# A change to a kernel

A Trainium2 kernel in raw Bass. Each change is traced through the code before it is run; then its result is given, and at the end why.

## The inputs

From the reference program:

~~~python
D_MODEL = 2048
BATCH = 1
SEQ = 256
DEPTH = 1
GRID_W = 64
CTX_LEN = 256
N_MIXERS = 2
S5_GROUP = 16
S5_GROUPS = D_MODEL // S5_GROUP
S5_STATE = 64
S5_DT_MIN = 0.001
S5_DT_MAX = 0.1
HG_HEADS = 16
HG_DK = D_MODEL // HG_HEADS
HG_DV = D_MODEL // HG_HEADS
HG_CHUNK = 32
MLP_HIDDEN = 4 * D_MODEL
NORM_EPS = 1e-6
DEPTH_2 = 2
CONV_DIM = D_MODEL // 2
CONV_GROUPS = 8
CONV_GROUP_DIM = CONV_DIM // CONV_GROUPS
CONV_WIDTH = 31
CONV_PAD = (CONV_WIDTH - 1) // 2
SGU_DIM = D_MODEL // 2
SGU_HEADS = 8
SGU_HEAD_DIM = SGU_DIM // SGU_HEADS
CHUNK = 128
IN_DIM = 2 * CONV_DIM + 2 * SGU_DIM
MIX_DIM = CONV_DIM + SGU_DIM
FNET_GROUPS = 8
FNET_GROUP_DIM = D_MODEL // FNET_GROUPS
D_FF = ((8 * D_MODEL + 3 * 256 - 1) // (3 * 256)) * 256
N_EVEN = (DEPTH_2 + 1) // 2
N_ODD = DEPTH_2 // 2
RMS_EPS = 1e-6
LN_EPS = 1e-5
_first_inputs = second_inputs
_narrow_inputs = second_inputs
_drawn_inputs = setup_inputs
def setup_inputs(seed=0):
    out = dict(first_inputs(seed))
    for name, value in second_inputs(seed + 1).items():
        if name != "x":
            out[name + "_2"] = value
    return out
def setup_inputs(seed=0):
    import zlib
    import numpy as np
    out = dict(_drawn_inputs(seed))
    spreads = {}
    factors = {}
    for name, (base, spread) in spreads.items():
        noise = np.random.default_rng([zlib.crc32(name.encode()), seed]).standard_normal(out[name].shape)
        drawn = base * np.exp(spread * noise) if base else spread * noise
        out[name] = __import__('jax').numpy.asarray(drawn.astype(out[name].dtype))
    for name, factor in factors.items():
        out[name] = (out[name] * factor).astype(out[name].dtype)
    return out
~~~

## The kernel

This version passes the check below. Parts that the changes do not touch are left out, as marked.

~~~python
from contextlib import ExitStack
import numpy as np
import concourse.bass as bass
from concourse import mybir
F32 = mybir.dt.float32
F32R = mybir.dt.float32r
I32 = mybir.dt.int32
ALU = mybir.AluOpType
ACT = mybir.ActivationFunctionType
AX = mybir.AxisListType
P = 128
D = 2048
KT = D // P
TOK = 256
L = 8
NCH = TOK // L
# ... lines 17 to 19 left out
NCB = KT * CB
POW = L + 1
UK, UN = 4, 512
SLOTS = 4
NT = UN // P
EPS = 1e-6
# ... lines 26 to 37 left out
def s5_consts():
    sel_g = np.zeros((P, 2, P // 2), np.float32)
    sel_c = np.zeros((P, 2, P // 2), np.float32)
    for g in range(P):
        sel_g[g, g % 2, g // 2] = 1.0
    for r in range(P):
        g, h = divmod(r, GRP)
        sel_c[r, g % 2, (g // 2) * GRP + h] = 1.0
    eye = np.tile(np.eye(GRP, dtype=np.float32), (GT, 1))
    eye_c = np.tile(np.eye(NCH, dtype=np.float32), (P // NCH, 1))
    group = np.repeat(np.eye(GT, dtype=np.float32), GRP, axis=0)
    spread = np.tile(np.eye(GRP, dtype=np.float32), (GT, L))
    return np.concatenate([sel_g.reshape(P, P), sel_c.reshape(P, P), eye, eye_c, group, spread], axis=1)
class Chain:
    def __init__(self, eng, sem, base=0):
        self.eng, self.sem, self.n, self.base = eng, sem, 0, base
    def __call__(self, ins):
        self.n += 1
        return ins.then_inc(self.sem, 1)
    def settle(self, but=0):
        self.eng.wait_ge(self.sem, self.base + (self.n - but))
def two_layer_kernel(nc, a, out):
    ctx = ExitStack()
    with ctx:
        def sem(name):
            return ctx.enter_context(nc.semaphore(name))
        size_of = {F32: 4, F32R: 4, I32: 4}
        class Region:
            def __init__(self, start, end):
                self.at, self.end = start, end
            def __call__(self, name, shape, dt=F32):
                n = size_of[dt] * int(np.prod(shape[1:]))
                t = nc.alloc_sbuf_tensor_at(name, shape, dt, offset=self.at)
                self.at += (n + 31) // 32 * 32
                assert self.at <= self.end, (name, self.at - self.end)
                return t
        KB = 1024
        whole = Region((nc.sbuf_base + 63) // 64 * 64, nc.sbuf_usable_end)
        raw = whole("raw", [P, SLOTS, UK, UN])
        xin_at = whole.at
        xin = whole("xin", [P, KT, 2 * TOK], F32R)
        consts = whole("consts", [P, 2 * P])
        ident, ones = consts[:, 0:P], consts[:, P:2 * P]
# ... lines 81 to 86 stand in the diff
                        ("mix_g", 32), ("ffn_g", 32), ("final_g", 16), ("fnet_b", 16), ("dw_b", 8),
                        ("cln_g", 8), ("cln_b", 8), ("sln_g", 8), ("sln_b", 8), ("dw_w", 248)]:
            cols[name] = at
            at += n
        assert at == 4 * P
        s5 = Region(work_at, whole.end)
# ... lines 93 to 95 left out
        ab = s5("ab", [P, 4, NCB, L])
        xc = s5("xc", [64, L, P])
        xt = s5("xt", [64, GT, L, GRP])
        cond = s5("cond", [P, KT, 63])
# ... lines 100 to 111 left out
        u = [s5(f"u{i}", [P, GT, 2 * NCH]) for i in range(2)]
        bd = s5("bd", [P, CB, 2, 2, GRP])
        pt_at = s5.at
        pt = [s5(f"pt{i}", [P, 2, CB, 2 * NCH]) for i in range(2)]
        mz_at = s5.at
        mz = s5("mz", [P, 2, CB, 2 * NCH])
        mz_end = s5.at
        turned = Region(mz_at, mz_end)("turned", [P, 2, CB, NCH])
        r8 = s5("r8", [P, CB, 2 * NCH])
        st = s5("st", [P, 2, CB, NCH])
# ... lines 122 to 126 left out
        adarow = s5("adarow", [P, UN])
# ... lines 128 to 135 left out
        sel_g, sel_c = s5c[:, 0:P], s5c[:, P:2 * P]
        eye, eye_c = s5c[:, 256:272], s5c[:, 272:304]
        group, spread = s5c[:, 304:312], s5c[:, 312:440]
        braw = Region(cpow_at, craw_at)("braw", [P, 2, 2, NST * GRP])
        lpa = Region(ew_at, rw_at)("lpa", [P, 2, NCB, POW])
        prow = Region(rows_at, cpow_at)
        prows = prow("prows", [P, 5, P])
        arow = prow("arow", [P, 3, P])
        ldt = prow("ldt", [P, 2])
        crow = prow("crow", [2 * KT, P])
# ... lines 146 to 152 stand in the diff
        hid_at = gm.at
        hid = gm("hid", [P, KT, 2 * TOK], F32R)
        y_at = gm.at
        y = gm("y", [P, KT, TOK])
        xr = gm("xr", [P, KT, TOK])
# ... lines 158 to 161 left out
        x_rows = Region(hid_at, y_at)("x_rows", [P, 2, D])
        z = Region(hid_at, y_at)("z", [P, 2 * KT, TOK])
        hf = Region(hid_at, y_at)("hf", [P, KT, TOK])
        out_rows = Region(hid_at + 16 * KB, y_at)("out_rows", [P, 4, D // 2])
        sq_x = Region(xin_at, xin_at + 32 * KB)("sq_x", [P, KT, TOK])
        QZ = 8 * KB
        wsr = Region(hid_at + QZ, hid_at + QZ + 4 * KB)("wsr", [P, 8, P])
        wst = Region(hid_at + QZ + 4 * KB, hid_at + 2 * QZ)("wst", [P, 8, P])
        vt = Region(hid_at + 3 * QZ, y_at)("vt", [P, 2, 8, P])
# ... lines 171 to 173 left out
        conv_in = Region(y_at, y_at + 16 * KB)("conv_in", [P, 8, pad_w])
        conv_sq = Region(y_at, y_at + QZ)("conv_sq", [P, 8, TOK])
        sgub = Region(y_at + 15 * KB, y_at + 16 * KB)("sgub", [8, P])
        dft = Region(y_at, y_at + 16 * KB)("dft", [P, 3, 2, TOK])
        acc = ctx.enter_context(nc.psum_tensor("acc", [P, 8, 512], F32))
# ... lines 179 to 184 stand in the diff
                  a["s5_c_im"][0].rearrange("d (k g) h p -> k (g h) d p", g=GT)]
        b_view = [a["s5_b_re"][0].rearrange("d g p h -> g d (p h)"), a["s5_b_im"][0].rearrange("d g p h -> g d (p h)")]
        def rows(v):
            return v.rearrange("(r p) -> r p", p=P)
        par_src = [rows(a["b_mod"][0][2 * D:6 * D]), rows(a["norm_mix_post"][0]), rows(a["norm_mlp_pre"][0]),
# ... lines 190 to 198 left out
            while done < n:
                k = min(n - done, P - at % P)
                par_dma.append((at // P, at % P, k, v[done:done + k, :]))
                at += k
                done += k
# ... lines 204 to 210 stand in the diff
        cond_silu, cond_tr, cond_ready = sem("cond_silu"), sem("cond_tr"), sem("cond_ready")
        cond_zero = sem("cond_zero")
        par_tr, par_sb = sem("par_tr"), sem("par_sb")
        ldt_wide, a_tr = sem("ldt_wide"), sem("a_tr")
        b_sel, b_sb = sem("b_sel"), sem("b_sb")
        angle_ready, sin_ready = sem("angle_ready"), sem("sin_ready")
        cof_ready, lp_ready, tables_ready = sem("cof_ready"), sem("lp_ready"), sem("tables_ready")
        prep, dve_step, mod_step, pool_prep, pool_step = (
            sem(n) for n in ("prep", "dve_step", "mod_step", "pool_prep", "pool_step"))
        mod_raw, mod_sb, mod_tr, mod_t = sem("mod_raw"), sem("mod_sb"), sem("mod_tr"), sem("mod_t")
        x_tile, c_tile, xt_scaled = sem("x_tile"), sem("c_tile"), sem("xt_scaled")
        u_tr, u_sb = sem("u_tr"), sem("u_sb")
        v_done, s_done, y_done = sem("v_done"), sem("s_done"), sem("y_done")
        y_gelu, zt_zero, z_tr, z_hi, z_lo = (sem(n) for n in ("y_gelu", "zt_zero", "z_tr", "z_hi", "z_lo"))
        c_sel, c_sb, cpow_done = sem("c_sel"), sem("c_sb"), sem("cpow_done")
        k_done, r_sb, r_out, t_in = sem("k_done"), sem("r_sb"), sem("r_out"), sem("t_in")
        lpp_sb, bpow_done, e_tr, e_sb = sem("lpp_sb"), sem("bpow_done"), sem("e_tr"), sem("e_sb")
        bd_zero, bd_sb, r8_zero, r8_sb, phase_done = (
            sem(n) for n in ("bd_zero", "bd_sb", "r8_zero", "r8_sb", "phase_done"))
# ... lines 230 to 232 left out
        REST = FF % (KT * P) // UN
# ... lines 234 to 256 left out
        (hi_ready, lo_ready, pe_unit, x_turned, folded, gate_act, h_ready, hid_hi, hid_ready, y_added, y_zero, x_rows_in,
# ... lines 258 to 262 left out
         out_done) = (sem(n) for n in """
# ... lines 264 to 276 left out
        SEAMS = [
            Seam(0, MLP[1], lambda k: coef[:, k:k + 1], lambda k: coef[:, KT + k:KT + k + 1],
                 lambda k: ada[:, KT + k:KT + k + 1], hf, True),
# ... lines 280 to 285 left out
        def GEMM_SP(sp):
            def unit(u, slot, src, k, col, early=None):
                if early is not None and early < SLOTS:
                    sp.wait_ge(ada_unit, ADA_UNITS - SLOTS + early + 1)
                else:
                    sp.wait_ge(lo_ready, u - (SLOTS - 1))
                sp.dma_start(raw[:, slot, :, :], src[:, ds(k * UK, UK), ds(col, UN)]).then_inc(raw_ready[slot], 16)
            def block_(u, src, col, k0=0):
                for k in range(4):
                    unit(u + k, k, src, k0 + k, col)
            for k in range(4):
                unit(k, k, w_glu, k, 0, early=k)
            block_(4, w_glu, D)
            sp.wait_ge(z_lo, KT)
            sp.wait_ge(ada_done, 1)
            for t in range(2):
                sp.dma_start(x_rows[:, t, :], x2[t * P:(t + 1) * P, :]).then_inc(x_rows_in, 16)
            def glu(i):
                block_(8 * i, w_glu, i * UN)
                block_(8 * i + 4, w_glu, i * UN + D)
            with sp.Fori(1, 4) as i:
                glu(i)
            with sp.Fori(0, MLP_PARTS) as q:
                with sp.Fori(0, 4) as i:
                    block_(32 * q + (4 * i + MLP[0]), w_in, q * (4 * UN) + i * UN)
                with sp.Fori(0, 4) as i:
                    block_(32 * q + (4 * i + (MLP[0] + 16)), w_out, i * UN, q * 4)
            with sp.Fori(0, 2) as i:
                block_(8 * i + AB_IN[0], w_ab_in, i * UN)
                block_(8 * i + (AB_IN[0] + 4), w_ab_in, i * UN + D // 2)
            with sp.Fori(0, 4) as i:
                block_(4 * i + (AB_IN[0] + 16), w_ab_in, i * UN + D)
# ... lines 318 to 321 left out
            with sp.Fori(0, 4) as i:
                block_(4 * i + AB_OUT[0], w_ab_out, i * UN)
            def ffn(l, base):
                with sp.Fori(0, FULL) as q:
                    with sp.Fori(0, 4) as i:
                        block_(48 * q + (8 * i + base), w_gate[l], q * (4 * UN) + i * UN)
                        block_(48 * q + (8 * i + (base + 4)), w_up[l], q * (4 * UN) + i * UN)
                    with sp.Fori(0, 4) as i:
                        block_(48 * q + (4 * i + (base + 32)), w_down[l], i * UN, q * 4)
                b2 = base + 48 * FULL
                with sp.Fori(0, REST) as i:
                    block_(8 * i + b2, w_gate[l], i * UN + FULL * 4 * UN)
                    block_(8 * i + (b2 + 4), w_up[l], i * UN + FULL * 4 * UN)
                b3 = b2 + 8 * REST
                for v in range(4 * REST):
                    unit(b3 + v, v % SLOTS, w_down[l], 4 * FULL + v % REST, v // REST * UN)
# ... lines 338 to 341 left out
            with sp.Fori(1, 4) as i:
                block_(4 * i + FNET[0], w_fnet, i * UN)
            ffn(1, FFN1[0])
            for t in range(4):
                dh, th = divmod(t, 2)
                sp.wait_ge(final_sb, t + 1)
                sp.dma_start(out[0, th * P:(th + 1) * P, dh * (D // 2):(dh + 1) * (D // 2)],
                             out_rows[:, t, :]).then_inc(out_done, 16)
            sp.wait_ge(out_done, 64)
        def GEMM_PE(pe):
            def block_(u, blk, half, operand, ready=None, units=4, slot0=0, between=None):
# ... lines 353 to 356 left out
                for k in range(units):
                    slot = (slot0 + k) % SLOTS
# ... lines 359 to 361 left out
                    for q in range(UK):
                        for n in range(NT):
                            w = slice(q * UN + n * P, q * UN + (n + 1) * P)
                            bank, kt = ps[4 * half + n], UK * k + q
                            pe.matmul(bank, w_hi[:, slot, w], operand[:, kt, :], start=(kt == 0), stop=False)
                            ins = pe.matmul(bank[:, 0:TOK], w_lo[:, slot, w], operand[:, kt, 0:TOK],
                                            start=False, stop=(kt == UK * units - 1))
# ... lines 369 to 455 left out
            def ffn(base, x0, hid0):
# ... lines 457 to 471 left out
                for n in range(4):
                    block_(u2 + REST * n, b2 + n, n % 2, hid, hid_from(hid0 + 4 * FULL), REST, REST * n % SLOTS)
# ... lines 474 to 518 left out
            for t in range(4):
                dh, th = divmod(t, 2)
# ... lines 521 to 524 left out
        def first_high_parts(act, slots):
            for slot in slots:
                act.wait_ge(raw_ready[slot], 16 * (ADA_UNITS // SLOTS + 1))
                act.activation(w_hi[:, slot, :], raw[:, slot, :, :].rearrange("p k n -> p (k n)"), ACT.Copy).then_inc(hi_ready, 1)
        def first_low_parts(dve, slots):
            for slot in slots:
                dve.wait_ge(hi_ready, slot + 1)
                dve.tensor_tensor(w_lo[:, slot, :], raw[:, slot, :, :].rearrange("p k n -> p (k n)"),
                                  w_hi[:, slot, :].bitcast(F32), ALU.subtract).then_inc(lo_ready, 1)
        def GEMM_ACT(act):
            def split_unit(u, slot, dma, early=False):
                act.wait_ge(raw_ready[slot], dma)
                if not early:
                    act.wait_ge(pe_unit, u - (SLOTS - 1))
                act.activation(w_hi[:, slot, :], raw[:, slot, :, :].rearrange("p k n -> p (k n)"), ACT.Copy).then_inc(hi_ready, 1)
            ADA_DMA = ADA_UNITS // SLOTS
            def split(grp, early=False, slots=range(SLOTS)):
                for slot in slots:
                    split_unit(4 * grp + slot, slot, 16 * grp + 16 * (ADA_DMA + 1), early)
            def seam(s):
                if s.post:
                    for c in range(NCK):
                        act.wait_ge(y_added, (Y_MLP, Y_FFN0)[s.n] - NCK + c + 1)
                        act.activation(s.sq[:, CH * c:CH * (c + 1), :], y[:, CH * c:CH * (c + 1), :], ACT.Square).then_inc(y_sq, 1)
                    act.wait_ge(y_ms, s.n + 1)
                    act.activation(rs[:, 0, :], rs[:, 0, :], ACT.Sqrt).then_inc(y_root, 1)
                for c in range(NCK):
                    act.wait_ge(x_new, NCK * s.n + c + 1)
                    act.activation(s.sq[:, CH * c:CH * (c + 1), :], xr[:, CH * c:CH * (c + 1), :], ACT.Square).then_inc(x_sq, 1)
# ... lines 554 to 564 left out
            def hidden(n, chunk, half):
                act.wait_ge(h_ready, n + 1)
                act.activation(hid[:, ds(CH * chunk, CH) if not isinstance(chunk, int) else slice(CH * chunk, CH * (chunk + 1)), 0:TOK],
                               tmp[:, half], ACT.Copy).then_inc(hid_hi, 1)
# ... lines 569 to 612 left out
            for half in range(2):
                split(G + 1 + 2 * half)
                split(G + 2 + 2 * half)
                act.wait_ge(folded, AB_IN[1] + 2 * half + 2)
                gate = z[:, 8 + 4 * half:12 + 4 * half, :]
# ... lines 618 to 629 left out
            act.activation(conv_sq[:, :, :], z[:, 0:8, :], ACT.Square).then_inc(conv_sqd, 1)
            act.wait_ge(v_centred, 1)
            act.activation(tmp[:, :, :, :].rearrange("p a b t -> p (a b) t"), z[:, 24:32, :], ACT.Square).then_inc(v_sqd, 1)
# ... lines 633 to 669 left out
        def GEMM_DVE(dve):
            MUL, ADD, SUB = ALU.mult, ALU.add, ALU.subtract
            def split(grp, slots=range(SLOTS)):
                for slot in slots:
                    dve.wait_ge(hi_ready, 4 * grp + (slot + 1))
                    dve.tensor_tensor(w_lo[:, slot, :], raw[:, slot, :, :].rearrange("p k n -> p (k n)"),
                                      w_hi[:, slot, :].bitcast(F32), SUB).then_inc(lo_ready, 1)
            def fold(units_done, half, dst, done=None):
                dve.wait_ge(pe_unit, units_done)
                dve.tensor_reduce(dst, acc[:, 4 * half:4 * half + 4, :].rearrange("p a (t b) -> p a b t", t=2),
# ... lines 680 to 689 left out
            def seam(s):
                n = s.n
                if s.post:
                    dve.wait_ge(y_sum, n + 1)
                    rsqrt(n + 1, ps[0][:, 0:TOK], 0, y_ms, y_root, y_rs, D, EPS)
# ... lines 695 to 701 left out
                rsqrt(n + 1, ps[1][:, 0:TOK], 1, x_ms, x_root, x_rs, D, EPS)
# ... lines 703 to 710 left out
            def hidden(n, c, half):
                dve.wait_ge(hid_hi, n + 1)
                rest(hid, tmp[:, half], chunk(c), hid_ready)
            def add_to_y(units, blk, half, c, n, hidden_before):
                dve.wait_ge(hid_ready, hidden_before)
                dve.wait_ge(y_added, n)
                fold(units, half, tmp[:, half])
                dve.wait_ge(folded, blk + 1)
                dve.tensor_tensor(y[:, chunk(c), :], y[:, chunk(c), :], tmp[:, half], ADD).then_inc(y_added, 1)
            def ffn(base, s, hid0, gate0, y0, zeros):
# ... lines 721 to 746 left out
                ahead = SLOTS
                for c in range(4):
                    upto = REST * (c + 2) if c < 3 else REST * 4
                    for v in range(ahead, min(upto, REST * 4)):
                        split(g2 + v // SLOTS, [v % SLOTS])
# ... lines 752 to 758 left out
            dve.tensor_tensor(coef[:, 0:KT], ada[:, 0:KT], par[:, cols["mix_post"]:cols["mix_post"] + KT], MUL).then_inc(y_added, 1)
            dve.tensor_tensor(coef[:, 2 * KT:3 * KT], ada[:, 3 * KT:4 * KT], par[:, cols["mlp_post"]:cols["mlp_post"] + KT], MUL).then_inc(hid_ready, 1)
            dve.scalar_tensor_tensor(coef[:, KT:2 * KT], ada[:, 2 * KT:3 * KT], 1.0, par[:, cols["mlp_pre"]:cols["mlp_pre"] + KT],
# ... lines 762 to 793 left out
            def convolve(tiles, first, last):
                if first == 0:
# ... lines 796 to 798 left out
                    first = 1
                before = (4 - CONV_POOL) * W_CONV if tiles[0] > CONV_POOL else 0
                with dve.Fori(first, last) as w:
                    for n, k in enumerate(tiles):
# ... lines 803 to 892 left out
        def GEMM_POOL(pool):
# ... lines 894 to 913 left out
                        pool.wait_ge(conv_mul, step + 1 - CONV_POOL)
                        pool.tensor_tensor(z[:, k, :], z[:, k, :], conv_tmp[:, step % 2, :], ALU.add).then_inc(conv_pool, 1)
                    step += 1
            pool.wait_ge(xin_ready, X_MIX + NCK)
            pool.memset(yflat, 0.0).then_inc(y_zero, 1)
# ... lines 919 to 934 stand in the diff
            for n, v in enumerate([a["s5_a_re"], a["s5_a_im"]]):
                sp.dma_start(arow[:, n, :], v[0].rearrange("d (q s) p -> (d q) (s p)", s=2)).then_inc(lam_in, 16)
            sp.dma_start(ldt[:, :], a["s5_log_dt"][0].rearrange("d (q s) -> (d q) s", s=2)).then_inc(lam_in, 16)
            sp.dma_start(crow[0:KT, :], rows(a["c_ctx"])).then_inc(crow_in, 16)
            sp.dma_start(crow[KT:2 * KT, :], rows(a["c"][0])).then_inc(crow_in, 16)
# ... lines 940 to 948 stand in the diff
            def load_x(n):
                for s in range(2):
                    sp.dma_start(xc[s * NCH:(s + 1) * NCH, :, :], xch[s][:, :, n * P:(n + 1) * P]).then_inc(x_tile, 16)
            def toeplitz(n, b):
                sp.wait_ge(r_sb, n + 1)
                sp.dma_start(r_dram[b].rearrange("g h m -> (g h) m"), rw[:, :]).then_inc(r_out, 16)
                sp.wait_ge(r_out, 16 * (n + 1))
                if n:
                    sp.wait_ge(y_done, n)
                for j in range(L):
# ... lines 959 to 980 stand in the diff
                toeplitz(n, n % 2)
                if n + 3 < KT:
                    sp.wait_ge(c_sel, n + 3)
                    load_c(n + 3)
                    sp.wait_ge(xt_scaled, n + 3)
# ... lines 986 to 989 left out
        def _(pe):
# ... lines 991 to 1002 left out
            def select_b(n):
                ri, d = n % 2, n // 2
                for h in range(GRP):
                    bank = ps[3 + 2 * (n % 2) + h // 8]
                    for s in range(2):
                        ins = pe.matmul(bank[s * NST:(s + 1) * NST, (h % 8) * 64:(h % 8 + 1) * 64],
                                        braw[:, ri, d, h:NST * GRP:GRP], sel_g[:, s * 64:(s + 1) * 64], start=True, stop=True)
                ins.then_inc(b_sel, 1)
            def select_c(n):
                pe.wait_ge(c_tile, 32 * (n + 1))
                for ri in range(2):
                    for d in range(2):
                        for s in range(2):
# ... lines 1016 to 1030 stand in the diff
                    ins = pe.matmul(ps[3][:, 256 + 4 * r:260 + 4 * r], adarow[:, r * P:(r + 1) * P], eye_c[:, 16 + 4 * b:20 + 4 * b],
                                    start=True, stop=True)
                ins.then_inc(ada_col, 1)
            def ada_columns():
                pe.wait_ge(ada_sb, 5)
                for r in range(NT):
# ... lines 1037 to 1048 left out
            def transpose_e(n, part):
                pe.wait_ge(bpow_done, n + 1)
                for q in (2 * part, 2 * part + 1):
                    if q == 0:
                        pe.wait_ge(mod_t, n + 1)
                        pe.wait_ge(c_sb, min(n + 2, KT))
                    if q >= 2:
                        pe.wait_ge(e_sb, 4 * n + (q - 1))
                    for r in range(4):
                        ri, cb = divmod(4 * q + r, CB)
                        ins = pe.transpose(ps[3 + 2 * (q % 2)][:, r * P:(r + 1) * P], bpow[:, ri, cb, :], ident)
                    ins.then_inc(e_tr, 1)
            def lag_blocks(n, b):
                pe.wait_ge(cpow_done, n + 1)
                pe.wait_ge(bd_sb, n + 1)
                pe.wait_ge(lpp_sb, min(n + 2, KT))
                pe.wait_ge(e_sb, 4 * (n + 1))
                for d in range(2):
                    to = 7 * GRP * (1 - d)
                    for ri in range(2):
                        for kp in range(GT // 2):
                            ins = pe.matmul(ps[5][32 * kp:32 * kp + 32, to:to + P],
                                            bd[:, 4 * d + kp, ri, :, :].rearrange("p s h -> p (s h)"), cpow[b][:, ri, 4 * d + kp, :],
                                            start=(d + ri == 0), stop=(d + ri == 2), skip_group_check=True)
                ins.then_inc(k_done, 1)
            def states(n, b):
# ... lines 1075 to 1078 left out
                for ri in range(2):
                    for cb in range(CB):
                        d, kp = divmod(cb, GT // 2)
# ... lines 1082 to 1086 left out
            def outputs(k, b):
                pe.wait_ge(s_done, k + 1)
                pe.wait_ge(t_in, 16 * L * (k + 1))
                for half in range(2):
                    for term in range(5):
                        for q in range(4):
                            g = 4 * half + q
                            kp, s = divmod(g, 2)
                            o = ps[6][32 * q:32 * q + NCH, half * P:(half + 1) * P]
                            if term == 0:
                                ins = pe.matmul(o, u[b][:, g, NCH:2 * NCH], tw[:, g, :], start=True, stop=False)
                                continue
                            d, ri = divmod(term - 1, 2)
# ... lines 1100 to 1102 left out
            def output_transposes(n):
# ... lines 1104 to 1106 left out
                for i in range(L):
                    ins = pe.matmul(ps[7][:, 256 + i * NCH:256 + (i + 1) * NCH], zt[:, i, :], eye_c, start=True, stop=True)
                ins.then_inc(z_tr, 1)
            pe.wait_ge(s5c_in, 16)
            pe.wait_ge(b_in, 32)
            select_b(0)
            select_b(1)
            pe.wait_ge(b_sb, 1)
            select_b(2)
            pe.wait_ge(b_sb, 2)
# ... lines 1117 to 1147 stand in the diff
                    select_c(k + 3)
                if k + 2 < KT:
                    transpose_x(k + 2)
                if k >= 0:
                    output_transposes(k)
# ... lines 1153 to 1163 stand in the diff
        @block.scalar
        def _(act):
            for t, r, k, v in par_dma:
                act.dma_start(prows[r:r + k, t, :], v).then_inc(par_in, 16)
            for r, v in pre_dma:
# ... lines 1169 to 1173 left out
            act.activation(cond[:, :, 15], ps[7][:, KT:2 * KT], ACT.Copy)
            act.activation(cond[:, :, 47:49], ps[7][:, 0:2 * KT].rearrange("p (q k) -> p k q", q=2), ACT.Copy).then_inc(cond_ready, 1)
            act.wait_ge(angle_ready, 1)
            act.activation(tv[4][:, :], tv[4][:, :], ACT.Sin)
            act.activation(tv[5][:, :], tv[5][:, :], ACT.Sin).then_inc(sin_ready, 1)
            def copy_b(n):
                ri, d = n % 2, n // 2
                act.wait_ge(b_sel, n + 1)
                for half in range(2):
                    o = bb[:, ri, :, half * 8:half * 8 + 8].rearrange("p (k d q) h -> p k d q h", k=KT, d=2)[:, :, d]
                    i_ = ps[3 + 2 * (n % 2) + half][:, :].rearrange("p (h k q) -> p k q h", h=8, k=KT)
                    ins = act.activation(o, i_, ACT.Copy)
                ins.then_inc(b_sb, 1)
            def copy_c(n, b):
                act.wait_ge(c_sel, n + 1)
                if n > 1:
                    act.wait_ge(cpow_done, n - 1)
# ... lines 1191 to 1205 stand in the diff
                    ins = act.activation(bd[r, :, :, s, :].rearrange("p b r h -> p r b h"), bb[r, :, n * CB:(n + 1) * CB, :], ACT.Copy)
                ins.then_inc(bd_sb, 1)
            def copy_lam_powers(n):
                if n:
                    act.wait_ge(e_sb, 4 * n)
                act.activation(ps[5][:, 256:400].rearrange("p (r b m) -> p r b m", r=2, b=CB), lp[:, :, n * CB:(n + 1) * CB, :], ACT.Copy).then_inc(lpp_sb, 1)
            def copy_r8(n):
                act.activation(r8[:, :, 1:2 * NCH], r8all[:, n * CB:(n + 1) * CB].unsqueeze(2).broadcast_to([P, CB, 2 * NCH - 1]), ACT.Copy).then_inc(r8_sb, 1)
            def copy_e(n):
                if n:
                    act.wait_ge(v_done, n)
                for q in range(4):
                    act.wait_ge(e_tr, 4 * n + (q + 1))
                    act.activation(ew[:, :, :, :].rearrange("p r b m -> p (r b m)")[:, q * 512:(q + 1) * 512],
# ... lines 1220 to 1226 stand in the diff
                act.wait_ge(c_sel, min(n + 2, KT))
                act.activation(modt[:, :], ps[3][:, 288:320], ACT.Copy).then_inc(mod_t, 1)
            def normalise_x(n):
                act.wait_ge(x_tile, 32 * (n + 1))
                if n:
                    act.wait_ge(u_tr, n)
                for j in range(L):
                    ins = act.activation(xt[:, :, j, :], xc[:, j, :].rearrange("c (g h) -> c g h", g=GT), ACT.Copy,
                                         scale=rstd_x[:, j:j + 1])
                ins.then_inc(xt_scaled, 1)
            def modulate_u(n, b):
                act.wait_ge(u_tr, n + 1)
                act.wait_ge(mod_t, n + 1)
                for q in range(2):
                    for g in range(GT):
                        i = q * GT + g
                        ins = act.activation(u[b][:, g, q * NCH:(q + 1) * NCH], ps[6][:, g * 64 + q * NCH:g * 64 + (q + 1) * NCH],
                                             ACT.Identity, bias=modt[:, 16 + i:17 + i], scale=modt[:, i:i + 1])
                ins.then_inc(u_sb, 1)
            def gelu(k):
# ... lines 1247 to 1251 left out
                for q in range(4):
                    r = slice(32 * q, 32 * q + NCH)
                    ins = act.activation(zt[r, :, :].rearrange("c i (f q h) -> c f i q h", f=2, q=4)[:, :, :, q],
                                         ps[6][r, 0:2 * P].rearrange("c (f i h) -> c f i h", f=2, i=L), ACT.Gelu_apprx_tanh)
                ins.then_inc(y_gelu, 1)
            def copy_output(n):
                act.wait_ge(z_tr, n + 1)
                act.activation(xin[:, n:n + 1, 0:TOK].rearrange("p o (c i) -> p (o i) c", i=L),
# ... lines 1260 to 1268 stand in the diff
            act.wait_ge(par_tr, 1)
            act.activation(par[:, :], ps[1][:, :], ACT.Copy)
# ... lines 1271 to 1282 stand in the diff
            copy_c(1, 1)
            modulate_u(0, 0)
            copy_e(0)
            copy_lam_powers(1)
            normalise_x(1)
# ... lines 1288 to 1299 stand in the diff
                        first_high_parts(act, (0, 1))
                    gelu(k)
# ... lines 1302 to 1330 stand in the diff
        def _(dve):
            def tt(o, x, y, op):
                return dve.tensor_tensor(o, x, y, op)
            MUL, ADD, SUB = ALU.mult, ALU.add, ALU.subtract
            def cmul(c, o, x, y, t):
# ... lines 1336 to 1352 left out
            T = [t[:, :] for t in tv]
# ... lines 1354 to 1384 left out
            for n, part in enumerate((6.28125, 1.93500518798828125e-3, 3.019915981956753e-7)):
# ... lines 1386 to 1394 left out
            dve.tensor_scalar(T[5], T[5], LIM, -LIM, ALU.min, ALU.max).then_inc(angle_ready, 1)
# ... lines 1396 to 1402 left out
            uu, un = [T[12], T[13]], [T[14], T[15]]
            cmul(c, uu, [cs, sn], [cs, sn], T[16:18])
            c.settle()
            cmul(c, un, uu, uu, T[16:18])
            c.settle()
            cmul(c, uu, un, un, T[16:18])
            c.settle()
            c(tt(T[16], uu[0], uu[0], MUL))
            c(tt(T[17], uu[1], uu[1], MUL))
# ... lines 1412 to 1419 left out
            c(tt(uu[0], uu[0], T[16], MUL))
            c(tt(uu[1], uu[1], T[16], MUL))
# ... lines 1422 to 1438 left out
            def powers(tab, w, n):
                c(dve.memset(tab[0][:, :, 0:1], 1.0))
                c(dve.memset(tab[1][:, :, 0:1], 0.0))
                for ri in range(2):
                    c(dve.tensor_copy(tab[ri][:, :, 1:2], w[ri].unsqueeze(2)))
                have = 2
                while have < n:
                    k = min(have - 1, n - have)
                    c.settle()
                    cmul(c, [t[:, :, have:have + k] for t in tab], [t[:, :, 1:1 + k] for t in tab],
                         [t[:, :, have - 1:have].broadcast_to([P, NCB, k]) for t in tab], [lpt[:, r, :, 0:k] for r in range(2)])
                    have += k
                c.settle()
            dve.wait_ge(b_sel, 4)
            powers([lpa[:, 0], lpa[:, 1]], lam, POW)
# ... lines 1454 to 1498 left out
            def modulation(c, b):
                dve.wait_ge(mod_raw, b + 1)
                sc, sh = [mraw[:, b, :].rearrange("p (r v q) -> p r v q", v=2, q=2)[:, :, v] for v in range(2)]
                b_sh, b_sc, gain = [par2[:, KT * v + 4 * b:KT * v + 4 * b + 4].unsqueeze(2).broadcast_to([P, 4, 2]) for v in range(3)]
                c.settle()
                c(tt(msum[:, :, :], sc, b_sc, ADD))
                c(tt(mcol[:, :, 1, :], sh, b_sh, ADD))
                c.settle(1)
                c(dve.scalar_tensor_tensor(mcol[:, :, 0, :], msum[:, :, :], 1.0, gain, ADD, MUL))
                c.settle()
                tt(mrhs[:, 4 * b:4 * b + 4, :].rearrange("p n (c g) -> p (n c) g", g=GT),
                   mcol[:, :, :, :].rearrange("p n a q -> p (n a q)").unsqueeze(2).broadcast_to([P, 16, GT]),
                   group.unsqueeze(1).broadcast_to([P, 16, GT]), MUL).then_inc(mod_sb, 1)
# ... lines 1512 to 1515 left out
                   vw(xin[:, n:n + 1, 0:TOK].bitcast(F32)), SUB).then_inc(z_lo, 1)
            cm = Chain(dve, mod_step)
            dve.wait_ge(par_sb, 1)
            dve.wait_ge(s5c_in, 16)
            dve.wait_ge(cond_tr, 1)
# ... lines 1521 to 1530 stand in the diff
            cmul(c, un, [ab[:, 2, :, L - 1], ab[:, 3, :, L - 1]], uu, T[16:18])
            c.settle()
            powers([ab[:, 0], ab[:, 1]], un, L)
            dve.tensor_copy(T[0], T[1]).then_inc(tables_ready, 1)
            dve.wait_ge(bpow_done, 1)
            copy_lags(c0, 0)
            powers_of_b(c0, 1)
            def rotate(c, k, b):
# ... lines 1539 to 1560 left out
                z = [ps[2 - ri].rearrange("p (b n) -> p b n", b=CB)[:, :, NCH - 1:2 * NCH - 1] for ri in range(2)]
                w = [pt[b][:, ri, :, NCH - 1:2 * NCH - 1] for ri in range(2)]
# ... lines 1563 to 1579 left out
                    if ri == 0:
                        c.settle(2)
                ins.then_inc(s_done, 1)
            for k in range(KT):
                rotate(c0, k, k % 2)
                if k + 1 < KT:
# ... lines 1586 to 1593 stand in the diff
                if k == KT - 1:
                    dve.wait_ge(ada_col, 5)
                    tt(ada[:, :].rearrange("p (n r) -> p n r", r=NT), ps[3][:, 0:4 * KT].rearrange("p (r n) -> p n r", r=NT),
                       par[:, 0:4 * KT].rearrange("p (n r) -> p n r", r=NT), ADD).then_inc(ada_done, 1)
            dve.wait_ge(lpp_sb, KT)
            dve.wait_ge(cpow_done, KT)
# ... lines 1600 to 1605 left out
        def _(pool):
# ... lines 1607 to 1628 left out
            def powers_of_c(c, n, b):
                pool.wait_ge(c_sb, n + 1)
# ... lines 1631 to 1645 left out
            def phases(c, n, b):
# ... lines 1647 to 1649 left out
                x, y = [[ab[:, 2 * w + ri, n * CB:(n + 1) * CB, :] for ri in range(2)] for w in range(2)]
# ... lines 1651 to 1663 left out
            pool.memset(cond[:, :, :].rearrange("p k c -> p (k c)"), 0.0).then_inc(cond_zero, 1)
# ... lines 1665 to 1683 left out
def kernel(**inputs):
# ... lines 1685 to 1687 left out
    arrays.update(c_main=main_consts(), c_s5=s5_consts(), c_dft=dft_tables())
# ... lines 1689 to 1691 left out
    out = nc.dram_tensor("out_0_dram", (1, TOK, D), F32, kind="ExternalOutput").ap()
# ... lines 1693 to 1695 left out
~~~

## The check

Each version is built for the chip and then run in the instruction-level simulator with its race detector on. The run must end, and the outputs must be finite and agree with the reference within bounds. A version can fail by a data race, a semaphore race, a deadlock, NaN or inf, wrong values, a read of memory that it has not written, or a refusal by the build. The simulator fills memory that was never written with NaN and refuses most reads of bytes that still belong to an earlier tile.

## Change 1, to the kernel above

~~~diff
--- before.py
+++ after.py
@@ -81,6 +81,7 @@
         par = whole("par", [P, 4 * P])
         ada = whole("ada", [P, 4 * KT])
         rstd_x = whole("rstd_x", [64, L])
+        ss_x = whole("ss_x", [P, L // 2])
         work_at = whole.at
         cols, at = {}, 0
         for name, n in [("b_mod", 64), ("mix_post", 16), ("mlp_pre", 16), ("mlp_post", 16), ("s5_d", 16),
@@ -146,7 +147,7 @@
         tmps = Region(pt_at, mz_end)
         tv = [tmps(f"tv{i}", [P, NCB]) for i in range(24)]
         lpt = Region(zt_at, zt_end)("lpt", [P, 2, NCB, L // 2])
-        xs = Region(xin_at, xin_at + 32 * KB)("xs", [64, L // 2, D])
+        xs = Region(xin_at, xin_at + 32 * KB)("xs", [P, L // 2, D])
         gm = Region(work_at, whole.end)
         w_hi = gm("w_hi", [P, SLOTS, UK * UN], F32R)
         w_lo = gm("w_lo", [P, SLOTS, UK * UN], F32R)
@@ -179,6 +180,7 @@
         ps = [acc[:, i, :] for i in range(8)]
         r_dram = nc.dram_tensor("r_scratch", [2, GT, GRP, 15 * GRP], F32, kind="Internal").ap()
         x2, ctx2 = a["x"][0], a["ctx"][0]
+        xwide = [v.rearrange("(c f j) d -> (c f) j d", f=2, j=L // 2) for v in (ctx2, x2)]
         xch = [ctx2.rearrange("(c j) d -> c j d", j=L), x2.rearrange("(c j) d -> c j d", j=L)]
         w_mod = a["w_mod"][0].rearrange("(k p) n -> p k n", p=P)
         c_view = [a["s5_c_re"][0].rearrange("d (k g) h p -> k (g h) d p", g=GT),
@@ -204,7 +206,7 @@
         pre_dma = [(0, rows(a["b_mod"][0][0:D])), (KT, rows(a["b_mod"][0][D:2 * D])), (2 * KT, rows(a["norm_mix_pre"][0]))]
         const_in, lam_in, crow_in, s5c_in, b_in, par_in = (
             sem(n) for n in ("const_in", "lam_in", "crow_in", "s5c_in", "b_in", "par_in"))
-        xs_in, xs_sq = sem("xs_in"), sem("xs_sq")
+        xs_in, xs_sq, ss_tr = sem("xs_in"), sem("xs_sq"), sem("ss_tr")
         ss_ready, rstd_root, rstd_ready = sem("ss_ready"), sem("rstd_root"), sem("rstd_ready")
         raw_ready = [sem(f"raw_ready{s}") for s in range(SLOTS)]
         ada_unit, ada_sb, ada_col, ada_done = sem("ada_unit"), sem("ada_sb"), sem("ada_col"), sem("ada_done")
@@ -919,16 +921,17 @@
             pool.wait_ge(f_lo, 8)
             pool.memset(yflat, 0.0).then_inc(y_zero, 1)
         block = ctx.enter_context(nc.Block())
-        MOD = [(0, 1), (2, 3), (6, 8), (10, 12)]
-        ADA = [4, 5, 7, 9, 11] + list(range(13, 24))
-        BLOCK_COL = {MOD[b][v]: (1 - v) * D + b * UN for b in range(4) for v in range(2)}
-        BLOCK_COL.update({m: 2 * D + n * UN for n, m in enumerate(ADA)})
-        def ada_units(queue, m, units=range(UK)):
-            col = BLOCK_COL[m]
-            for k in units:
+        ORDER = [("mod", b, v) for b in range(4) for v in range(2)] + [("ada", n) for n in range(KT)]
+        BLOCK_COL = [2 * D + b[1] * UN if b[0] == "ada" else (1 - b[2]) * D + b[1] * UN for b in ORDER]
+        BLOCK_WINDOW = [15 - b[1] if b[0] == "ada" else 47 - (16 + 4 * b[1] + 2 * b[2]) for b in ORDER]
+        FIRST_UNIT = [8 + 11 * (r // 2) + 5 * (r % 2) for r in range(KT + 1)]
+        assert FIRST_UNIT[KT] == 4 * len(ORDER)
+        def ada_load(queue, first, last):
+            for i in range(first, min(last, 4 * len(ORDER))):
+                m, k = divmod(i, SLOTS)
                 if m:
-                    queue.wait_ge(ada_unit, 4 * m + (k - 3))
-                queue.dma_start(raw[:, k, :, :], w_mod[:, k * UK:(k + 1) * UK, col:col + UN]).then_inc(raw_ready[k], 16)
+                    queue.wait_ge(ada_unit, i - 3)
+                queue.dma_start(raw[:, k, :, :], w_mod[:, k * UK:(k + 1) * UK, BLOCK_COL[m]:BLOCK_COL[m] + UN]).then_inc(raw_ready[k], 16)
         @block.sync
         def _(sp):
             sp.dma_start(consts[:, :], a["c_main"]).then_inc(const_in, 16)
@@ -940,9 +943,11 @@
             sp.dma_start(s5c[:, :], a["c_s5"]).then_inc(s5c_in, 16)
             for ri in range(2):
                 sp.dma_start(braw[:, ri, :, :], b_view[ri]).then_inc(b_in, 16)
-            def load_xs(half):
-                for s in range(2):
-                    sp.dma_start(xs[s * NCH:(s + 1) * NCH, :, :], xch[s][:, 4 * half:4 * half + 4, :]).then_inc(xs_in, 16)
+            def load_xs():
+                for h in range(2):
+                    for s in range(2):
+                        sp.dma_start(xs[s * 64:(s + 1) * 64, :, h * (D // 2):(h + 1) * (D // 2)],
+                                     xwide[s][:, :, h * (D // 2):(h + 1) * (D // 2)]).then_inc(xs_in, 16)
             def load_c(n):
                 for ri in range(2):
                     sp.dma_start(craw[:, ri, :, :], c_view[ri][n]).then_inc(c_tile, 16)
@@ -959,22 +964,18 @@
                     sp.dma_start(tw[j * GRP:(j + 1) * GRP, :, :],
                                  r_dram[b, :, :, (L - 1 - j) * GRP:(2 * L - 1 - j) * GRP].rearrange("g h m -> h g m")
                                  ).then_inc(t_in, 16)
-            load_xs(0)
-            ada_units(sp, 0)
             load_c(0)
+            load_xs()
+            ada_load(sp, 0, 4)
             load_x(0)
-            sp.wait_ge(xs_sq, 4)
-            load_xs(1)
-            ada_units(sp, 1)
-            ada_units(sp, 2)
+            ada_load(sp, 4, 8)
             sp.wait_ge(c_sel, 1)
             load_c(1)
-            ada_units(sp, 3)
             sp.wait_ge(xt_scaled, 1)
             load_x(1)
+            ada_load(sp, 8, 12)
             sp.wait_ge(c_sel, 2)
             load_c(2)
-            ada_units(sp, 4)
             sp.wait_ge(xt_scaled, 2)
             load_x(2)
             for n in range(KT):
@@ -1016,15 +1017,14 @@
                             ins = pe.matmul(ps[3][s * NST:(s + 1) * NST, (2 * ri + d) * 64:(2 * ri + d + 1) * 64],
                                             craw[:, ri, d, :], sel_c[:, s * 64:(s + 1) * 64], start=True, stop=True)
                 ins.then_inc(c_sel, 1)
-            def ada_rows(m, window, units=range(UK)):
-                for kk in units:
+            def ada_rows(first, last):
+                for i in range(first, last):
+                    m, kk = divmod(i, SLOTS)
                     pe.wait_ge(raw_ready[kk], 16 * (m + 1))
                     for q in range(UK):
-                        ins = pe.matmul(ps[0][32 * q:32 * q + 32, :], cond[:, kk * UK + q, window:window + 32], raw[:, kk, q, :],
-                                        start=(m + kk == 0), stop=(kk == UK - 1), skip_group_check=True)
+                        ins = pe.matmul(ps[0][32 * q:32 * q + 32, :], cond[:, kk * UK + q, BLOCK_WINDOW[m]:BLOCK_WINDOW[m] + 32],
+                                        raw[:, kk, q, :], start=(i == 0), stop=(kk == UK - 1), skip_group_check=True)
                     ins.then_inc(ada_unit, 1)
-            def mod_rows(b, v):
-                ada_rows(MOD[b][v], 47 - (16 + 4 * b + 2 * v))
             def mod_columns(b):
                 pe.wait_ge(ada_sb, b + 1)
                 for r in range(NT):
@@ -1117,31 +1117,41 @@
             select_b(3)
             pe.wait_ge(cond_ready, 1)
             transpose_parameters()
-            mod_rows(0, 0)
-            mod_rows(0, 1)
+            pe.wait_ge(b_sb, 3)
+            select_c(0)
+            pe.wait_ge(xs_sq, 4)
+            pe.wait_ge(angle_ready, 1)
+            for f in range(2):
+                ins = pe.matmul(ps[2][0:64, 4 * f:4 * f + 4], sel_g[:, f * 64:(f + 1) * 64], ss_x[:, :], start=True, stop=True)
+            ins.then_inc(ss_tr, 1)
+            ada_rows(0, 8)
             pe.wait_ge(b_sb, 4)
+            pe.wait_ge(c_sb, 1)
             mod_columns(0)
-            select_c(0)
-            mod_rows(1, 0)
-            pe.wait_ge(c_sb, 1)
+            pe.wait_ge(mod_raw, 1)
+            select_c(1)
             spread_modulation(0)
-            select_c(1)
             transpose_x(0)
             transpose_e(0, 0)
             transpose_e(0, 1)
-            mod_rows(1, 1)
             for k in range(-1, KT):
                 if k + 1 < KT:
-                    lag_blocks(k + 1, (k + 1) % 2)
+                    if k >= 0:
+                        lag_blocks(k + 1, (k + 1) % 2)
                     states(k + 1, (k + 1) % 2)
+                    if k < 0:
+                        lag_blocks(0, 0)
+                    i0, i1 = FIRST_UNIT[k + 1], FIRST_UNIT[k + 2]
+                if k in (1, 3, 5):
+                    mod_columns((k + 1) // 2)
                 if k >= 0:
                     outputs(k, k % 2)
+                if k in (1, 3, 5):
+                    pe.wait_ge(mod_raw, (k + 3) // 2)
                 if k + 1 < KT:
-                    if k in (-1, 2, 4):
-                        pe.wait_ge(ada_sb, {-1: 2, 2: 3, 4: 4}[k])
-                    ada_rows(ADA[k + 1], 15 - (k + 1), (0, 1))
-                if k in (-1, 2, 4):
-                    mod_columns({-1: 1, 2: 2, 4: 3}[k])
+                    if k in (1, 3, 5):
+                        pe.wait_ge(ada_sb, (k + 3) // 2)
+                    ada_rows(i0, i0 + 2)
                 if k + 2 < KT:
                     spread_modulation(k + 2)
                 if k + 3 < KT:
@@ -1153,11 +1163,11 @@
                 if k + 2 < KT:
                     transpose_e(k + 2, 0)
                 if k + 1 < KT:
-                    ada_rows(ADA[k + 1], 15 - (k + 1), (2, 3))
+                    ada_rows(i0 + 2, i0 + 4)
                 if k + 2 < KT:
                     transpose_e(k + 2, 1)
-                if 0 <= k < 4:
-                    mod_rows(2 + k // 2, k % 2)
+                if k + 1 < KT:
+                    ada_rows(i0 + 4, i1)
                 if k == KT - 2:
                     ada_columns()
             GEMM_PE(pe)
@@ -1191,15 +1201,15 @@
                 act.activation(ct[b][:, 0, :, :].rearrange("p b h -> p (b h)"), ps[3][:, 0:128], ACT.Copy)
                 act.activation(ct[b][:, 1, :, :].rearrange("p b h -> p (b h)"), ps[3][:, 128:256], ACT.Copy,
                                scale=-1.0).then_inc(c_sb, 1)
-            def copy_adarow(n, m):
-                act.wait_ge(ada_unit, 4 * m + 4)
+            def copy_adarow(n, units):
+                act.wait_ge(ada_unit, units)
                 if n:
                     act.wait_ge(ada_col, n)
                 act.activation(adarow[:, :], ps[0][:, :], ACT.Copy).then_inc(ada_sb, 1)
-            def square_x(half):
-                act.wait_ge(xs_in, 32 * (half + 1))
-                for j in range(4):
-                    act.activation(xs[:, j, :], xs[:, j, :], ACT.Square, accum_out=rstd_x[:, 4 * half + j:4 * half + j + 1]).then_inc(xs_sq, 1)
+            def square_x():
+                act.wait_ge(xs_in, 64)
+                for j in range(L // 2):
+                    act.activation(xs[:, j, :], xs[:, j, :], ACT.Square, accum_out=ss_x[:, j:j + 1]).then_inc(xs_sq, 1)
             def block_diagonal_b(n):
                 for s in range(2):
                     r = slice(s * NST, (s + 1) * NST)
@@ -1220,7 +1230,6 @@
                                    ps[3 + 2 * (q % 2)], ACT.Copy).then_inc(e_sb, 1)
             def copy_modulation(b):
                 act.wait_ge(ada_col, b + 1)
-                act.wait_ge(c_sel, (1, 3, 6, 8)[b])
                 act.activation(mraw[:, b, :], ps[3][:, 256:272], ACT.Copy).then_inc(mod_raw, 1)
             def copy_spread(n):
                 act.wait_ge(mod_tr, n + 1)
@@ -1260,9 +1269,9 @@
                                ps[7][:, 256:512].rearrange("p (i c) -> p i c", i=L), ACT.Copy).then_inc(z_hi, 1)
             copy_b(0)
             copy_b(1)
-            square_x(0)
             copy_b(2)
             copy_b(3)
+            square_x()
             act.wait_ge(bd_zero, 1)
             act.wait_ge(b_sb, 4)
             block_diagonal_b(0)
@@ -1271,12 +1280,11 @@
             act.activation(par2[:, :], ps[7][:, 0:3 * KT], ACT.Copy).then_inc(par_sb, 1)
             act.wait_ge(lp_ready, 1)
             copy_lam_powers(0)
-            square_x(1)
-            copy_adarow(0, MOD[0][1])
-            copy_modulation(0)
             copy_c(0, 0)
             act.wait_ge(ss_ready, 1)
             act.activation(rstd_x[:, :], rstd_x[:, :], ACT.Sqrt).then_inc(rstd_root, 1)
+            copy_adarow(0, 8)
+            copy_modulation(0)
             act.wait_ge(rstd_ready, 1)
             normalise_x(0)
             copy_spread(0)
@@ -1288,12 +1296,13 @@
             act.wait_ge(r8_zero, 1)
             act.wait_ge(tables_ready, 1)
             copy_r8(0)
-            copy_adarow(1, MOD[1][1])
             for k in range(-1, KT):
                 if k >= 0:
                     if k + 1 < KT:
                         act.wait_ge(s_done, k + 1)
                         copy_r8(k + 1)
+                    if k in (1, 3, 5):
+                        copy_modulation((k + 1) // 2)
                     if k == KT - 1:
                         act.wait_ge(bd_sb, KT)
                         act.wait_ge(bpow_done, KT)
@@ -1302,29 +1311,30 @@
                 if k + 2 < KT:
                     act.wait_ge(k_done, k + 2)
                     block_diagonal_b(k + 2)
-                if k in (-1, 2, 4):
-                    copy_modulation({-1: 1, 2: 2, 4: 3}[k])
                 if k + 2 < KT:
                     copy_spread(k + 2)
                 if k + 3 < KT:
                     copy_c(k + 3, (k + 3) % 2)
                 if k + 2 < KT:
                     modulate_u(k + 2, k % 2)
-                    ada_units(act, ADA[k + 1] + 1, (0, 1))
+                    i = FIRST_UNIT[k + 1]
+                    ada_load(act, i + 4, i + 6)
                 if k >= 0:
                     copy_output(k)
                 if k + 2 < KT:
                     copy_e(k + 2)
-                    ada_units(act, ADA[k + 1] + 1, (2, 3))
+                    ada_load(act, i + 6, i + 8)
                 if k + 3 < KT:
                     copy_lam_powers(k + 3)
                     normalise_x(k + 3)
-                if 0 <= k < 4:
-                    ada_units(act, ADA[k + 1] + 2)
-                if k in (1, 3):
-                    copy_adarow(2 + k // 2, MOD[2 + k // 2][1])
+                if k + 2 < KT:
+                    ada_load(act, i + 8, FIRST_UNIT[k + 2] + 4)
                 if k == KT - 2:
-                    copy_adarow(4, ADA[KT - 1])
+                    ada_load(act, FIRST_UNIT[k + 1] + 4, FIRST_UNIT[k + 2])
+                if k in (0, 2, 4):
+                    copy_adarow(1 + k // 2, FIRST_UNIT[k + 2])
+                if k == KT - 2:
+                    copy_adarow(4, FIRST_UNIT[KT])
             first_high_parts(act, (2, 3))
             GEMM_ACT(act)
         @block.vector
@@ -1521,10 +1531,10 @@
             dve.wait_ge(b_sb, 4)
             dve.wait_ge(lp_ready, 1)
             c0 = Chain(dve, dve_step)
+            powers([ab[:, 2], ab[:, 3]], uu, L)
+            dve.wait_ge(ss_tr, 1)
+            dve.tensor_scalar(rstd_x[:, :], ps[2][0:64, 0:L], 1.0 / D, EPS, MUL, ADD).then_inc(ss_ready, 1)
             powers_of_b(c0, 0)
-            dve.wait_ge(xs_sq, 8)
-            dve.tensor_scalar(rstd_x[:, :], rstd_x[:, :], 1.0 / D, EPS, MUL, ADD).then_inc(ss_ready, 1)
-            powers([ab[:, 2], ab[:, 3]], uu, L)
             dve.wait_ge(rstd_root, 1)
             dve.reciprocal(rstd_x[:, :], rstd_x[:, :]).then_inc(rstd_ready, 1)
             modulation(cm, 0)
@@ -1586,8 +1596,8 @@
                     copy_lags(c0, k + 1)
                 if k:
                     finish(k - 1)
-                if k in (0, 3, 5):
-                    modulation(cm, {0: 1, 3: 2, 5: 3}[k])
+                if k in (1, 3, 5):
+                    modulation(cm, (k + 1) // 2)
                 if k + 2 < KT:
                     dve.wait_ge(s_done, k + 1)
                     powers_of_b(c0, k + 2)
~~~

### Trace

1. Hunks in order.
- `ss_x` [P, 4] is added, and later SBUF regions move by 32 bytes.
- `xs` grows from 64 to 128 partitions, same bytes per partition.
- `xwide` and semaphore `ss_tr` are new.
- `MOD`, `ADA` and `ada_units` become `ORDER`, `BLOCK_COL`, `BLOCK_WINDOW`, `FIRST_UNIT` and `ada_load`.
- SP: `load_c(0)` goes first, `load_xs` is one pass, units 0..11 load here.
- PE: `ada_rows(first, last)`, an `ss_tr` matmul into ps[2], `select_c(0)` earlier, `lag_blocks(0)` after `states(0)`, `mod_columns` at k = 1, 3, 5.
- ACT: `square_x` has four accumulations, `copy_modulation` loses its `c_sel` wait, later loads move.
- DVE: `powers(ab[2:4])` and the mean move before `powers_of_b(c0, 0)`; modulation moves to k = 1, 3, 5.

2. Statistics layout. `xwide` "(c f j) d -> (c f) j d" with f=2, j=4 puts token 8c+4f+j at partition 64s+2c+f, column j. `sel_g[g, g % 2, g // 2] = 1.0`, sliced at f, gathers parity-f rows to output row 32s+c, columns 4f..4f+3. That is rstd_x[32s+c, 4f+j], the layout `normalise_x` reads through `xc`. `xs` is 4·2048·4 = 32 KiB, exactly its region. Its four DMAs total 64, matched by `xs_in, 64`. `ss_x` is fully written by four ACTIVATEs before `xs_sq, 4`. F32 operands lie in SBUF and the output is 64 rows of PSUM: legal. The second `start=True` clears only bits, as the Trainium skill's PSUM page says, so the first four columns survive.

3. Is ps[2] free at that matmul? PE waits `angle_ready`, the increment on a DVE instruction that follows the parameter reads printed or skipped up to line 1395. Some DVE lines after 1395 are left out; a DVE read of ps[2] there cannot be excluded, but nothing printed shows one before the mean. Afterwards DVE reads ps[2] behind `ss_tr`. The next writer is `states(0)`, whose u operand follows `u_sb`, after `xt_scaled`, after `rstd_ready`, after that read. The chain holds for a consumer of u; the wait lines of `states` are hidden.

4. Block rows. An ada window starts at 15-n, so column 15 lands on row n; the widest window ends at 46 and misses 47. A mod window starts at 47-(16+4b+2v), between 17 and 31, missing column 15 and ending at most at 62. Columns 47 and 48 land on rows 16+4b+2v and the next. Rows are disjoint and zeros accumulate elsewhere. `start=(i == 0)` covers each of four quadrants once. Columns for mod are (1-v)D+512b, as before.

5. Unit counts. FIRST_UNIT = 8, 13, 19, 24, 30, 35, 41, ..., 85, 90, 96. SP loads 0..11. At k=-1 ACT loads 12-13, 14-15, 16; at k=0 (i=13) 17-18, 19-20, 21-22; at k=13 (i=85) 89-90, 91-92, 93; at k=14 94-95. There is no gap or repeat. Load i waits `i - 3`, meaning unit i-4, the previous tenant of that slot, is consumed. One DMA per `raw_ready[k]` is in flight, so 16(m+1) is exact.

6. Can ACT's waits hang with PE? At k=0, loads 17 and 18 need counts 14 and 15: PE has finished 13 and 14. Loads 19 and 20 need 16 and 17: units 15 and 16 come between the two `transpose_e` halves, which `copy_e(2)` already passed. Loads 21 and 22 need 18 and 19: units 17 and 18, loaded earlier in that trip. At k=14, loads 94 and 95 need 91 and 92, given by `ada_rows(90, 92)`. At the start, SP's loads 4..7 precede its `xt_scaled` wait, so ACT's `copy_adarow(0, 8)` before `normalise_x(0)` is fed. No cycle.

7. ps[0] reads against PE writes. `copy_adarow(0, 8)` is answered by `mod_columns(0)` waiting `ada_sb` 1. At ACT k=0 `copy_adarow(1, 19)` follows PE's last unit of that trip, and at k=1 PE waits `ada_sb` 2 before more rows. 19 ≥ 16, 30 ≥ 24 and 41 ≥ 32 mean the needed mod blocks are complete. The last copy waits for 96. `ada_col, n` protects `adarow` from being overwritten. These accesses never overlap.

8. The dropped `c_sel` wait: can ACT read ps[3] while PE writes it? At the start PE does `mod_columns(0)`, then waits `mod_raw` 1 before `select_c(1)`. At k=1 `mod_columns(1)` is followed by `outputs(1)` in ps[6], then `mod_raw, (k + 3) // 2` = 2, before `spread_modulation(3)`. k=3 and 5 give 3 and 4. In the other direction, ps[3] is quiet when `mod_columns(1)` writes: `lag_blocks(2)` waited `e_sb` 12, and `transpose_e(2, 0)` waited `c_sb` 4 and `mod_t` 3. For b=0 the waits are `b_sb` 4 and `c_sb` 1. `select_c(0)` into ps[3] waits `b_sb` 3, so `copy_b(2)` has read it. The replacement wait does the job of the old one.

9. Modulation deadline. DVE's `modulation(cm, 1)` at k=1 waits `mod_raw` 2, which ACT gives at k=1 after `s_done` 2, from `rotate` in that same DVE trip, earlier. Columns 4..7 are first spread at PE k=2; block 2 is ready from k=3 for k=6, block 3 from k=5 for k=10. In time, and circular nowhere.

10. `lag_blocks(0)` after `states(0)`: `lag_blocks` waited `e_sb, 4 * (n + 1)`, which for n=0 had also covered `ew`. ACT issues `modulate_u(0, 0)` before `copy_e(0)`, so `u_sb` alone would not cover `ew`. The four lines 1075-1078 that hold `states`' own waits are left out; whether they include `e_sb` is not visible. ACT's k=-1 wait on `k_done` 1 still gets its increment, because `states(0)` needs nothing after it on ACT.

11. DVE move. `powers([ab[:, 2], ab[:, 3]], uu, L)` uses uu, `lpt` and chain c, and ends with `c.settle()`; readers of `ab` come after `tables_ready`. The mean then reads PSUM behind `ss_tr`. PE reaches that with `c_tile` from `load_c(0)`, four squares and `angle_ready`, none of which needs DVE's later work. `rstd_x` passes DVE, ACT, DVE by `ss_ready` and `rstd_root`. Both orders keep every printed dependency.

12. Weighing. No printed line gives a fault. What remains is hidden: the waits inside `states`, and reads of ps[2] after `angle_ready`. The riskiest visible access is `copy_modulation` reading ps[3] without `c_sel`; it is closed by `pe.wait_ge(mod_raw, (k + 3) // 2)` and its start form. The forecast is a pass, with a data race on `ew` as the main alternative.

Verdict before the run: it passes the check (chance of passing: 77 in 100).

### Result

The version passed the check.

## Why change 1 passed

A near version deadlocked:

~~~text
DeadlockException: Deadlock detected!
simulate(): machine quiescent with 45 timeline(s) still parked — deadlock:
  core 0 I-11480: parked on SemWait { wait: SyncWait { sync_type: semaphore, id: 116, ant_name: Some("ada_unit"), wait_mode: sem_ge_imm, wait_value: Some(96), wait_reg: None }, receive_overhead_ns: 4 }
  core 0 I-13851: parked on SemWait { wait: SyncWait { sync_type: semaphore, id: 118, ant_name: Some("ada_col"), wait_mode: sem_ge_imm, wait_value: Some(5), wait_reg: None }, receive_overhead_ns: 7 }
[cut]
~~~

From that version to this one:

~~~diff
--- before.py
+++ after.py
@@ -1330,4 +1330,6 @@
                 if k + 2 < KT:
                     ada_load(act, i + 8, FIRST_UNIT[k + 2] + 4)
+                if k == KT - 2:
+                    ada_load(act, FIRST_UNIT[k + 1] + 4, FIRST_UNIT[k + 2])
                 if k in (0, 2, 4):
                     copy_adarow(1 + k // 2, FIRST_UNIT[k + 2])
~~~

The place most easily broken is the handover of the mixed list of 96 weight units between `ada_load` on SP and ACT and `ada_rows` on PE. Each ACT trip runs four units ahead, and its calls sit under `if k + 2 < KT:`, so they stop after k=13.

With `FIRST_UNIT[14]` = 85 and `FIRST_UNIT[15]` = 90, trip 13 loads 89 to 93: the last call ends at 90 + 4 = 94, exclusive. Units 94 and 95 are left to `ada_load(act, FIRST_UNIT[k + 1] + 4, FIRST_UNIT[k + 2])` under `if k == KT - 2:`, which is `ada_load(act, 94, 96)`.

The near version lacks those two lines. `ada_rows(94, 96)` then likely stays at its `raw_ready` wait, and `ada_unit` stops at 94. The message shows a wait for `ada_unit` 96, likely `copy_adarow(4, FIRST_UNIT[KT])`. It also shows one for `ada_col` 5, likely DVE's `dve.wait_ge(ada_col, 5)`, which needs `ada_columns()`, which needs `ada_sb` 5 from that copy.

In this version loads 94 and 95 wait for 91 and 92, and `ada_rows(90, 92)` reaches both without them. The rule comes from the code: every unit PE consumes must be loaded once, by a load whose wait needs only earlier units. The deadlock message bears out the part that every unit must be loaded.

On a chip. No chip run of this version is shown, and a pass in the simulator leaves that open.

The trace in hindsight. The forecast was right. Step 5 decided it: it counted the loads to "at k=14 94-95", exactly the two units the near version omits, and step 6 showed their waits of 91 and 92 are met by `ada_rows(90, 92)`. Recounted, one clause is false: step 11 says that readers of `ab` come after `tables_ready`, but DVE's own `cmul(c, un, [ab[:, 2, :, L - 1], ab[:, 3, :, L - 1]], uu, T[16:18])` reads it before that increment. That read is safe because it stands behind the `c.settle()` that ends `powers`, so the step's conclusion holds.

Step 3 rested on left-out DVE lines for ps[2], and step 10 on the unprinted waits of `states`, which it guessed stand in four left-out lines. The pass shows no fault in the run over `ew` or ps[2], but the printed code does not name the closing line for `ew`. The final doubt about a race on `ew` did not come true.

To carry over. When a prefetch is re-cut to run a fixed number of units ahead inside a guarded loop, count the units loaded in the last trips against those consumed, and check that a tail call supplies the rest with a wait that earlier units alone can meet.
